# A change to a kernel

A Trainium2 kernel in Tile. Each change is traced through the code before it is run; then its result is given, and at the end why.

## The inputs

From the reference program:

~~~python
D_MODEL = 1024
BATCH = 1
SEQ = 256
DEPTH = 1
GRID_W = 64
CTX_LEN = 256
HGRN_HEADS = 4
HGRN_DK = 128
HGRN_DV = 128
HGRN_W = HGRN_HEADS * HGRN_DK
GLA_HEADS = 4
GLA_DK = 64
GLA_DV = 128
GLA_WK = GLA_HEADS * GLA_DK
GLA_WV = GLA_HEADS * GLA_DV
GLA_GATE_RANK = 16
GLA_GATE_NORMALIZER = 16.0
CHUNK = 64
IN_SIZES = (HGRN_W, HGRN_W, HGRN_W, HGRN_W, HGRN_W,
            GLA_WK, GLA_WK, GLA_WV, GLA_GATE_RANK, GLA_GATE_RANK, GLA_WV,
            D_MODEL, D_MODEL)
IN_DIM = sum(IN_SIZES)
N_EXPERTS = 32
TOP_K = 4
D_EXPERT = 1024
SWIGLU_LIMIT = 7.0
SWIGLU_ALPHA = 1.702
MOE_BLOCK = 256
NORM_EPS = 1e-6
kernel_name = "hybrid_hgrn2_gla_moe_prefix_dit"
_drawn_inputs = setup_inputs
def setup_inputs(seed: int = 0) -> dict:
    key = jax.random.key(seed)
    ks = jax.random.split(key, 27)
    nrm = lambda k, shape, s: jax.random.normal(k, shape, jnp.float32) * s
    gain = lambda k, shape: 1.0 + 0.02 * jax.random.normal(k, shape, jnp.float32)
    D, E, F = D_MODEL, N_EXPERTS, D_EXPERT
    return {
        "x": nrm(ks[0], (BATCH, SEQ, D), 1.0),
        "c": nrm(ks[1], (BATCH, D), 1.0),
        "ctx": nrm(ks[2], (BATCH, CTX_LEN, D), 1.0),
        "c_ctx": nrm(ks[3], (D,), 1.0),
        "w_ada": nrm(ks[4], (DEPTH, D, 6 * D), 0.5 * D ** -0.5),
        "b_ada": nrm(ks[5], (DEPTH, 6 * D), 0.01),
        "g_pre_mix": gain(ks[6], (DEPTH, D)),
        "g_post_mix": gain(ks[7], (DEPTH, D)),
        "g_pre_ffn": gain(ks[8], (DEPTH, D)),
        "g_post_ffn": gain(ks[9], (DEPTH, D)),
        "w_in": nrm(ks[10], (DEPTH, D, IN_DIM), D ** -0.5),
        "hgrn_lb": nrm(ks[11], (DEPTH + 1, 2, HGRN_W), 0.1),
        "hgrn_norm_w": gain(ks[12], (DEPTH, HGRN_DV)),
        "gla_gk_w2": nrm(ks[13], (DEPTH, 2, GLA_GATE_RANK, GLA_WK), GLA_GATE_RANK ** -0.5),
        "gla_gk_b": nrm(ks[14], (DEPTH, 2, GLA_WK), 0.1),
        "gla_norm_w": gain(ks[15], (DEPTH, GLA_DV)),
        "w_up_a": nrm(ks[16], (DEPTH, HGRN_W, D), HGRN_W ** -0.5),
        "w_up_b": nrm(ks[17], (DEPTH, GLA_WV, D), GLA_WV ** -0.5),
        "w_o": nrm(ks[18], (DEPTH, D, D), D ** -0.5),
        "w_router": nrm(ks[19], (DEPTH, D, E), D ** -0.5),
        "b_router": nrm(ks[20], (DEPTH, E), 0.01),
        "w_gate": nrm(ks[21], (DEPTH, E, D, F), D ** -0.5),
        "b_gate": nrm(ks[22], (DEPTH, E, F), 0.01),
        "w_up": nrm(ks[23], (DEPTH, E, D, F), D ** -0.5),
        "b_up": nrm(ks[24], (DEPTH, E, F), 0.01),
        "w_down": nrm(ks[25], (DEPTH, E, F, D), F ** -0.5),
        "b_down": nrm(ks[26], (DEPTH, E, D), 0.01),
    }
def setup_inputs(seed=0):
    import zlib
    import numpy as np
    out = dict(_drawn_inputs(seed))
    spreads = {}
    factors = {'g_post_mix': 4.354,
     'g_post_ffn': 8.0,
     'hgrn_norm_w': 7.767,
     'gla_norm_w': 4.674,
     'b_router': 2.9,
     'b_gate': 8.0,
     'b_up': 8.0,
     'b_down': 8.0}
    for name, (base, spread) in spreads.items():
        noise = np.random.default_rng([zlib.crc32(name.encode()), seed]).standard_normal(out[name].shape)
        drawn = base * np.exp(spread * noise) if base else spread * noise
        out[name] = __import__('jax').numpy.asarray(drawn.astype(out[name].dtype))
    for name, factor in factors.items():
        out[name] = (out[name] * factor).astype(out[name].dtype)
    return out
~~~

## The kernel

This version passes the check below. Parts that the changes do not touch are left out, as marked.

~~~python
from contextlib import ExitStack
import concourse.bass as bass
import concourse.tile as tile
from concourse import mybir
from concourse.masks import make_identity
from concourse._compat import with_exitstack
F32 = mybir.dt.float32
F32R = mybir.dt.float32r
I32 = mybir.dt.int32
BF16 = mybir.dt.bfloat16
U32 = mybir.dt.uint32
AF = mybir.ActivationFunctionType
ALU = mybir.AluOpType
AX = mybir.AxisListType
ENG = mybir.EngineType
PSUM = bass.MemoryType.PSUM
P = 128
D = 1024
KT = D // P
L = 256
T = 512
NB = T // P
EPS = 1e-6
NE = 32
SLOTS = 64
NG = 2
UNIT = 2048
URGENT = 2000
# ... lines 29 to 34 stand in the diff
def kernel_body(
    ctx: ExitStack,
    tc: tile.TileContext,
    x, c, ctx_tok, c_ctx, w_ada, b_ada, g_pre_mix, g_post_mix, g_pre_ffn, g_post_ffn,
    w_in, hgrn_lb, hgrn_norm_w, gla_gk_w2, gla_gk_b, gla_norm_w, w_up_a, w_up_b, w_o,
    w_router, b_router, w_gate, b_gate, w_up, b_up, w_down, b_down,
    out,
    dbg=None,
):
    nc = tc.nc
    dbg = dbg or (lambda name, ap: None)
    def bcast_row(ap, n):
        return bass.AP(tensor=ap.tensor, offset=ap.offset, ap=[[0, P], [1, n]])
    def mm(o, a, b, start, stop):
        nc.tensor.matmul(o, lhsT=a, rhs=b, start=start, stop=stop, skip_group_check=True)
    def mm3(o, a, b, start, stop):
        mm(o, a[0], b[0], start, False)
        mm(o, a[0], b[1], False, False)
        mm(o, a[1], b[0], False, stop)
    def tr(o, i, n=P):
        nc.tensor.transpose(o, i, ident[:n, :n])
    const = ctx.enter_context(tc.tile_pool(name="const", bufs=1, side="left"))
    rings = [ctx.enter_context(tc.tile_pool(name="ring_a", bufs=RING_A, side="left"))]
    slots = [0] * RING_A
    scan_ctx = ExitStack()
    scan = scan_ctx.enter_context(tc.tile_pool(name="scan", bufs=1, side="left"))
    mix_ctx, mid_ctx = ExitStack(), ExitStack()
    mix = mix_ctx.enter_context(tc.tile_pool(name="mix", bufs=1, side="right"))
    mid = mid_ctx.enter_context(tc.tile_pool(name="mid", bufs=1, side="right"))
    ps_ctx = ExitStack()
    pb = ps_ctx.enter_context(tc.tile_pool(name="pb", bufs=3, space=PSUM))
    px = ps_ctx.enter_context(tc.tile_pool(name="px", bufs=2, space=PSUM))
    psc = ps_ctx.enter_context(tc.tile_pool(name="psc", bufs=1, space=PSUM))
    po = ps_ctx.enter_context(tc.tile_pool(name="po", bufs=2, space=PSUM))
    stream = []
    loaded = {}
    at = {"load": 0, "take": 0, "done": 0, "turn": 0}
    def cols(key, w, c0, n=256):
        stream.append((key, w[:, c0:c0 + n].rearrange("(kt p) n -> p kt n", p=P)))
    def rows_(key, w, k0, n):
        stream.append((key, w[k0 * P:(k0 + n) * P, :].rearrange("(kt p) n -> p kt n", p=P)))
    def load_more():
        while at["load"] < min(at["done"] + len(slots), len(stream)):
            key, src = stream[at["load"]]
            pool = rings[slots[at["turn"] % len(slots)]]
            at["turn"] += 1
            t = pool.tile([P, UNIT], F32, name="wt")
            v = t.rearrange("p (k n) -> p k n", k=src.shape[1])
            nc.sync.dma_start(v, src)
            loaded[key] = v
            at["load"] += 1
    def grow(name, n):
        rings.append(ctx.enter_context(tc.tile_pool(name=name, bufs=n, side="left", reuse_waits="tile")))
        slots[:] = [len(rings) - 1] * n + slots[at["turn"] % len(slots):] + slots[:at["turn"] % len(slots)]
        at["turn"] = 0
    def take(key, hold=False):
        assert stream[at["take"]][0] == key, (stream[at["take"]][0], key)
        if not hold:
            at["done"] = at["take"]
        load_more()
        at["take"] += 1
        return loaded.pop(key)
    def both(name, w, c0):
        for h in range(2):
            cols(f"{name}{h}", w, c0 + 256 * h)
    def ada_col(j, h):
        cols(f"ada{j}{h}", w_ada[0], 512 * j + 256 * h)
    later = [(j, h) for j in (6, 7, 8, 9, 4, 5, 10, 11) for h in range(2)]
    spread = {}
    def unit(name, h, w, c0, ada=0):
        cols(f"{name}{h}", w, c0 + 256 * h)
# ... lines 106 to 108 left out
    for i in range(4):
        ada_col(i // 2, i % 2)
        ada_col(2 + i // 2, i % 2)
        stream.append((f"first{i}", w_in[0, 2 * i * P:(2 * i + 2) * P, 0:1024].rearrange("(kt p) n -> p kt n", p=P)))
    for nm, c0, n in (("zb", C_ZB, 2), ("ia", C_IA, 2), ("qkb", C_QB, 1), ("vb", C_VB, 2), ("oga", C_OGA, 1),
                      ("ogb", C_OGB, 0), ("mga0", C_MGA, 0), ("mga1", C_MGA + 512, 0), ("mgb0", C_MGB, 0),
                      ("mgb1", C_MGB + 512, 0)):
        for h in range(2):
            unit(nm, h, w_in[0], c0, n)
    for nm, w in (("upa", w_up_a), ("upb", w_up_b)):
        for h in range(2):
            cols(f"{nm}{h}", w[0], 512 * h, 512)
    for h in range(4):
        cols(f"wo{h}", w_o[0], 256 * h)
# ... lines 123 to 129 stand in the diff
        if e == NE - 1:
            expert_units("u", e)
        if e:
            expert_units("d", e - 1)
        if e < NE - 1:
            expert_units("u", e)
    x_sb = mid.tile([P, 2, D], F32, name="v_a")
    ctx_sb = mid.tile([P, 2, D], F32, name="v_b")
    for dst, src in ((x_sb, x), (ctx_sb, ctx_tok)):
        for t in range(2):
            nc.sync.dma_start(dst[:, t], src[0, t * P:(t + 1) * P, :])
    rows = scan.tile([116, P], F32, name="rows")
    for r0, src in ((84, c), (92, c_ctx.unsqueeze(0)), (0, b_ada), (48, g_pre_mix), (56, g_pre_ffn),
                    (100, g_post_mix), (108, g_post_ffn), (80, gla_gk_b.rearrange("a b n -> a (b n)")),
                    (64, hgrn_lb.rearrange("a b n -> (a b n)").unsqueeze(0))):
        n = src.shape[1] // P
        nc.scalar.dma_start(rows[r0:r0 + n, :], src[0].rearrange("(r n) -> r n", n=P))
    load_more()
    ident = const.tile([P, P], F32, name="ident")
    make_identity(nc, ident)
    ones = scan.tile([P, P], F32, name="ones")
    nc.vector.memset(ones, 1.0)
    half = const.tile([P, 8], F32, name="half")
# ... lines 153 to 159 left out
    iota_s = const.tile([P, SLOTS], F32, name="iota_s")
    nc.gpsimd.iota(iota_s, pattern=[[1, SLOTS]], base=0, channel_multiplier=0,
                   allow_small_or_imprecise_dtypes=True)
    iota_e = iota_s[:, :NE]
    ones_h = const.tile([P, P], BF16, name="ones_h")
    nc.vector.memset(ones_h, 1.0)
    before_h = const.tile([P, P], BF16, name="before_h")
    nc.gpsimd.affine_select(out=before_h, in_=ones_h, pattern=[[1, P]], compare_op=ALU.is_ge, fill=0.0,
                            base=-1, channel_multiplier=-1)
    sel2 = const.tile([P, 2], F32, name="sel2")
    nc.vector.tensor_add(sel2, ident[:, 0:2], ident[:, 32:34])
    nc.vector.tensor_add(sel2, sel2, ident[:, 64:66])
    nc.vector.tensor_add(sel2, sel2, ident[:, 96:98])
# ... lines 173 to 178 left out
    def rsqrt_mean(dst, ss, n):
        nc.vector.tensor_scalar(dst, ss, 1.0 / n, EPS, op0=ALU.mult, op1=ALU.add)
        nc.gpsimd.tensor_tensor(dst, dst, half[:, :dst.shape[1]], op=ALU.pow)
    par_ps = px.tile([P, 4, P], F32, name="px")
    tr(par_ps[:, 0, 0:116], rows, 116)
    par = const.tile([P, 116], F32, name="par")
# ... lines 185 to 188 left out
    cst = scan.tile([P, KT, 32], F32, name="cst")
# ... lines 190 to 195 left out
    c_silu = const.tile([P, KT], F32, name="c_silu")
    nc.vector.tensor_copy(c_silu, cst[:, :, 0])
    one = const.tile([P, 1], F32, name="one")
    nc.vector.memset(one, 1.0)
    xn_t = [scan.tile([P, KT // 2, T], F32, name=nm) for nm in ("lf", "cum")]
    for i in range(4):
        src = (x_sb if i < 2 else ctx_sb)[:, i % 2]
        xn = scan.tile([P, D], F32, name=f"kt2{i % 2}")
        ss = scan.tile([P, 1], F32, name="ss", bufs=4)
        nc.scalar.activation(xn, src, AF.Square, accum_out=ss)
        rs = scan.tile([P, 1], F32, name="rs", bufs=4)
        rsqrt_mean(rs, ss, D)
        nc.vector.tensor_scalar(xn, src, rs, None, op0=ALU.mult)
        for g in range(2):
            pt = px.tile([P, 4, P], F32, name="px")
            for k in range(4):
                tr(pt[:, k], xn[:, (4 * g + k) * P:(4 * g + k + 1) * P])
            dst = xn_t[g][:, :, i * P:(i + 1) * P]
            if g:
                nc.vector.tensor_copy(dst, pt)
            else:
                nc.scalar.copy(dst, pt)
    mod = const.tile([P, 48, 2], F32, name="mod")
    def ada_rows(j, h):
        w = take(f"ada{j}{h}")
        ps = px.tile([P, 512], F32, name="px")
        for k in range(KT):
            g = 32 * (k % 4)
            mm(ps[g:g + 32, 0:256], cst[:, k, :], w[:, k, :], k < 4, k >= 4)
        ar = mix.tile([P, 256], F32, name="ar", bufs=2)
        nc.scalar.copy(ar, ps[:, 0:256])
        return ar
    def ada_cols(j, h):
        ar = ada_rows(j, h)
        pc = px.tile([P, 4, P], F32, name="px")
        for cc in range(2):
            mm(pc[:, cc, 0:2], ar[:, cc * P:(cc + 1) * P], sel2, True, True)
        s = slice(4 * j + 2 * h, 4 * j + 2 * h + 2)
        nc.vector.tensor_tensor(mod[:, s, :], pc[:, 0:2, 0:2], bada_t[:, s].unsqueeze(2).to_broadcast([P, 2, 2]),
                                op=ALU.add)
    def gate_rows(i, ps, dst):
        gc = const.tile([P, KT], F32, name="gc", bufs=2)
        nc.vector.tensor_mul(gc, mod[:, 16 + 24 * i:24 + 24 * i, 0], gains[:, i])
        for g in range(2):
            pg = ps()
            for k in range(4):
                mm(pg[:, k * P:(k + 1) * P], gc[:, 4 * g + k:4 * g + k + 1].to_broadcast([P, P]), ident, True, True)
            nc.scalar.copy(dst[:, g * 512:(g + 1) * 512], pg)
    unfinished = []
    def finish_ada():
        while unfinished:
            j, h, part = unfinished.pop(0)
            pc = px.tile([P, 4, P], F32, name="px")
# ... lines 249 to 252 left out
    def between(key):
# ... lines 254 to 256 left out
            part = mix.tile([P, 256], F32, name="ar", bufs=2)
# ... lines 258 to 261 left out
    def split(src):
        kk, n = src.shape[1:]
        pairs = []
        with tc.high_priority(offset=URGENT):
            for k0 in range(0, kk, kk // 2):
                hi, lo = (mix.tile([P, kk // 2, n], F32R, name=nm, bufs=3) for nm in ("whi", "wlo"))
# ... lines 268 to 280 left out
    for i in range(4):
# ... lines 282 to 287 left out
        for k in range(2 * i, 2 * i + 2):
            for s in range(2):
                src = xn_t[k // 4][:, k % 4, s * L:(s + 1) * L]
# ... lines 291 to 318 left out
    def proj_t(key, both_streams, evac):
        w = split(take(key))
        n = 2 if both_streams else 1
        for m in range(2):
            ps = pb.tile([P, 512], F32, name="pb")
# ... lines 324 to 331 left out
    def proj_m(key, ntok, evac):
        w = split(take(key))
        for t in range(ntok):
            ps = pb.tile([P, 512], F32, name="pb")
# ... lines 336 to 342 left out
    def decays(d, lf, n, kt, kk, q_t, esc, kscale):
# ... lines 344 to 382 left out
        ws = scan.tile([P, 3, n], F32, name=f"ws{n}{d}")
        nc.scalar.activation(ws, wx, AF.Exp, scale=esc)
# ... lines 385 to 395 left out
        for hh in range(2):
# ... lines 397 to 424 left out
    def states(br, n, v):
        gw = 4 // n
        m = P // gw
        res = []
        for d in range(2):
            kt, _, ws = br[d]
            first, second = (0, 1) if d == 0 else (1, 0)
            def keys_t(b):
                pt = px.tile([P, 4, P], F32, name="px")
# ... lines 434 to 462 left out
    def outputs(br, n, v, st, b):
# ... lines 464 to 466 left out
        for d in range(2):
            kt, qt, _ = br[d]
# ... lines 469 to 493 left out
    def readout(hl, o, b, gate):
        sq = scan.tile([P, 4, P], F32, name="ks", bufs=2)
        nc.scalar.activation(sq, o, AF.Square)
        ss = scan.tile([P, 4], F32, name="ss4", bufs=2)
        nc.vector.tensor_reduce(ss, sq, axis=AX.X, op=ALU.add)
        rs = scan.tile([P, 4], F32, name="rs4", bufs=2)
        rsqrt_mean(rs, ss, P)
        y = scan.tile([P, 4, P], F32, name="ks", bufs=2)
        nc.vector.tensor_tensor(y, o, rs.unsqueeze(2).to_broadcast([P, 4, P]), op=ALU.mult)
        nc.vector.tensor_tensor(y, y, gate[:, b].rearrange("p (h v) -> p h v", v=P), op=ALU.mult)
        pt = px.tile([P, 4, P], F32, name="px")
        for h in range(4):
            tr(pt[:, h], y[:, h])
        sl = slice(b * P, (b + 1) * P)
        nc.scalar.copy(hl[:, 0, :, sl], pt)
        nc.vector.tensor_sub(hl[:, 1, :, sl], pt, hl[:, 0, :, sl].bitcast(F32))
# ... lines 510 to 512 left out
    proj_t("qkb0", False, lambda m, o: nc.scalar.activation(q_b[:, m], o, AF.Copy, scale=0.125))
    proj_t("qkb1", True, lambda m, o: nc.scalar.copy(k_b[:, m], o))
    w_r = scan.tile([P, KT * 32], F32, name="w_r").rearrange("p (k n) -> p k n", k=KT)
    nc.scalar.dma_start(w_r, w_in[0, :, C_R:C_R + 32].rearrange("(kt p) n -> p kt n", p=P))
# ... lines 517 to 521 left out
    ps = pb.tile([P, 512], F32, name="pb")
    for s in range(2):
        for k0 in (0, 4):
            for i, part in enumerate((h_hi, h_lo)):
                for k in range(k0, k0 + 4):
                    g = 32 * (k % 4)
                    mm(ps[g:g + 32, s * L:(s + 1) * L], w_r[:, k], part[s][:, k].bitcast(F32),
                       k < 4 and i == 0, k >= 4 and i == 1)
    r_t = scan.tile([P, T], F32, name="r_t")
    nc.scalar.copy(r_t, ps)
    br_b = []
    for d in range(2):
        al = scan.tile([P, 4, T], F32, name="lf")
        ab = scan.tile([P, 4, T], F32, name="cum")
        for g in range(2):
            ps = pb.tile([P, 512], F32, name="pb")
            mm(ps, w2[:, d, g * P:(g + 1) * P], r_t, True, True)
            nc.vector.tensor_scalar(al[:, g], ps, gkb_t[:, 2 * d + g:2 * d + g + 1], None, op0=ALU.add)
        nc.scalar.activation(ab[:, :2], al[:, :2], AF.Abs)
        nc.scalar.activation(ab[:, :2], ab[:, :2], AF.Exp, scale=-1.0)
        nc.scalar.activation(ab[:, :2], ab[:, :2], AF.Ln, bias=1.0)
        nc.vector.scalar_tensor_tensor(al[:, :2], al[:, :2], 0.0, ab[:, :2], op0=ALU.min, op1=ALU.subtract)
# ... lines 544 to 546 left out
    for h in range(2):
        proj_m(f"vb{h}", NB, lambda t, o: nc.scalar.copy(v_b[:, t, h * 256:(h + 1) * 256], o))
# ... lines 549 to 560 left out
    late = ctx.enter_context(tc.tile_pool(name="late", bufs=1, side="left"))
    grow("ring_b", RING_B)
    x1 = late.tile([P, 2, D], F32, name="x1")
    for t in range(2):
        nc.scalar.dma_start(x1[:, t], x[0, t * P:(t + 1) * P, :])
    wr = late.tile([P, KT, NE], F32, name="wr")
    nc.scalar.dma_start(wr, w_router[0].rearrange("(kt p) e -> p kt e", p=P))
    cb = late.tile([P, NE], F32, name="cb")
    nc.scalar.dma_start(cb, bcast_row(b_router[0], NE))
    brows = []
    for bsrc in (b_gate, b_up):
        brow = mix.tile([P, 2, P], F32, name="ar", bufs=2)
# ... lines 573 to 575 left out
    for nm, brow in zip(("bg", "bu"), brows):
        bt = late.tile([P, 256], F32, name=nm)
        pt = px.tile([P, 4, P], F32, name="px")
        for a in range(2):
            tr(pt[:, a], brow[:, a])
        nc.vector.tensor_copy(bt, pt[:, 0:2].rearrange("p a n -> p (a n)"))
        bias_t.append(bt)
    def merge_gate(nm, name):
        dst = mid.tile([P, KT, L], F32, name=name)
        for n in range(2):
            for h in range(2):
                def evac(m, o):
                    nc.scalar.activation(dst[:, 4 * n + 2 * h + m], o, AF.Sigmoid)
                proj_t(f"{nm}{n}{h}", False, evac)
# ... lines 590 to 592 left out
    a2 = late.tile([P, KT], F32, name="a2")
    nc.vector.scalar_tensor_tensor(a2, mod[:, 32:40, 0], 1.0, gffn_t, op0=ALU.add, op1=ALU.mult)
    sh2 = mod[:, 24:32, 0]
    gt1 = late.tile([P, D], F32, name="gt1")
    gate_rows(0, lambda: pb.tile([P, 512], F32, name="pb"), gt1)
    pl = psc.tile([P, 4, P], F32, name="psc")
    for k in range(KT):
        mm(pl[:, 0, :NE], sh2[:, k:k + 1].to_broadcast([P, P]), wr[:, k], k == 0, k == KT - 1)
    nc.vector.tensor_add(cb, cb, pl[:, 0, :NE])
    nc.vector.tensor_tensor(wr, wr, a2.unsqueeze(2).to_broadcast([P, KT, NE]), op=ALU.mult)
    def logits(pl, src, n):
        pt = px.tile([P, 2, 2, P], F32, name="px")
        for k in range(2):
            for t in range(2):
                tr(pt[:, k, t], src[:, t, (2 * n + k) * P:(2 * n + k + 1) * P])
        tt = mix.tile([P, 2, 2, P], F32, name="tt")
        nc.scalar.copy(tt[:, 0], pt[:, 0])
        nc.vector.tensor_copy(tt[:, 1], pt[:, 1])
        for k in range(2):
            for t in range(2):
                mm(pl[:, t, :NE], tt[:, k, t], wr[:, 2 * n + k], n + k + t == 0, n + k + t == 5)
# ... lines 614 to 619 stand in the diff
    m_lo = mix.tile([P, KT, L], F32R, name="h_lo0")
    for i, (mg, y) in enumerate(((mga, y_a), (mgb, y_b))):
        for n in range(2):
            w = split(take(f"up{'ab'[i]}{n}"))
            for m in range(4):
                ps = pb.tile([P, 512], F32, name="pb")
                o = ps[:, :L]
                c_ = slice(m * P, (m + 1) * P)
                for k in range(4):
                    mm3(o, (w[k][0][:, c_], w[k][1][:, c_]), (y[:, 0, k], y[:, 1, k]), k == 0, k == 3)
                k = 4 * n + m
                with tc.high_priority(offset=URGENT):
                    nc.vector.tensor_mul(mg[:, k], mg[:, k], o)
                    if i:
                        nc.vector.tensor_add(mga[:, k], mga[:, k], mg[:, k])
                        nc.scalar.copy(m_hi[:, k], mga[:, k])
                        nc.vector.tensor_sub(m_lo[:, k], mga[:, k], m_hi[:, k].bitcast(F32))
# ... lines 637 to 646 stand in the diff
            s = slice(t * P, (t + 1) * P)
# ... lines 648 to 677 stand in the diff
        nc.vector.max_index(idx[:, t], top[:, t], lg[:, t])
    idf = mix.tile([P, 2, 4], F32, name="idf")
    nc.vector.tensor_copy(idf, idx[:, :, 0:4])
    hit = mix.tile([P, 8, NE], F32, name="ar", bufs=2)
# ... lines 682 to 688 stand in the diff
    mm(pp[:, 0, :NE], before_h, sel[:, 0], True, True)
    mm(pp[:, 1, :NE], ones_h, sel[:, 0], True, False)
    mm(pp[:, 1, :NE], before_h, sel[:, 1], False, True)
    mm(pp[:, 2, :NE], ones_h, sel[:, 0], True, False)
    mm(pp[:, 2, :NE], ones_h, sel[:, 1], False, True)
    pos = late.tile([P, 2, NE], F32, name="pos")
    nc.vector.scalar_tensor_tensor(pos, pp[:, 0:2, :NE], 1000.0, sel, op0=ALU.add, op1=ALU.mult)
    nc.vector.tensor_scalar(pos, pos, -1000.0, None, op0=ALU.add)
    s_first = late.tile([P, D], F32, name="gt1")[:, :2 * NG * SLOTS].rearrange("p (t e s) -> p t e s", t=2, e=NG)
# ... lines 698 to 730 stand in the diff
            src = pos[:, t, e0:e0 + n]
            if off:
                sh = moe.tile([P, n], F32, name="shp" + tag, bufs=2)
                nc.vector.tensor_scalar(sh, src, float(-off), None, op0=ALU.add)
                src = sh
# ... lines 736 to 744 stand in the diff
                mm(pg[:, j], xn2[:, t, k * P:(k + 1) * P], s[:, t], t == 0, t == 1)
        for j in range(4):
# ... lines 747 to 753 stand in the diff
    def values(ap, lo, hi, more_engines=()):
        return {en: nc.values_load(ap, engines=(en,), min_val=lo, max_val=hi,
                                   skip_runtime_bounds_check_because="made of comparisons")
                for en in (ENG.PE, ENG.Activation, ENG.DVE) + more_engines}
    def released():
        at["done"] = at["take"]
# ... lines 760 to 765 stand in the diff
                for q in range(P // ns):
                    mm(ps[q * ns:(q + 1) * ns, :n], x_(k), w[:, k % 2, q * n:(q + 1) * n], k == 0, k == KT - 1)
            if f"{nm}{e}" in ("g0", "u0"):
                released()
            if j == 1 and between:
# ... lines 771 to 777 stand in the diff
        return sb
    def turned(dst, sb, i, e):
        c = sb.shape[1] // P
        q = KT // c
        pt = qt_.tile([P, 4, P], F32, name="qt_")[:, :c]
        for cc in range(c):
            tr(pt[:, cc], sb[:, cc * P:(cc + 1) * P])
        b = bias_t[i].rearrange("p (e q c) -> p e c q", q=q, c=c)[:, e]
        nc.vector.tensor_tensor(dst.rearrange("p (c q s) -> p c q s", c=c, q=q),
                                pt.rearrange("p c (q s) -> p c q s", q=q),
                                b.unsqueeze(3).to_broadcast([P, c, q, P // q]), op=ALU.add)
    def gate(g, sb, e):
        turned(g, sb, 0, e)
        nc.vector.tensor_scalar(g, g, 7.0, None, op0=ALU.min)
        sg = moe.tile([P, 512], F32, name="sg")[:, :g.shape[1]]
        nc.scalar.activation(sg, g, AF.Sigmoid, scale=1.702)
        nc.vector.tensor_mul(g, g, sg)
    def up(dst, u, g, sb, e):
# ... lines 796 to 833 stand in the diff
        e = x_.e
        if e == 0:
            return
        for arm in tc.Switch(x_.tiles, 3):
            if arm == 0:
                continue
            ns = SLOTS // 2 if arm == 1 else SLOTS
            g = g_more[e % 2][:, :D * ns // P]
            xt = x_more[:, :, :, :ns]
# ... lines 843 to 897 stand in the diff
        x_.g = moe.tile([P, 512], F32, name="g")
        gate(x_.g, x_.gs, x_.e)
    def finish_up(x_, u):
        x_.u = u
        up(x_.u, x_.u, x_.g, x_.us, x_.e)
    last = None
    for e in range(NE):
        cur = Expert()
        cur.e = e
        i = e % NG
        if i == 0 and e:
            s4, xt4 = ahead
# ... lines 910 to 973 stand in the diff
def kernel(**inputs):
    import numpy as _np
    import concourse.bacc as _bacc
    import concourse.tile as _tile
    from concourse import mybir as _mybir
    from concourse.bass_utils import run_bass_kernel_spmd as _run
    nc = _bacc.Bacc("TRN2", target_bir_lowering=False, num_devices=1)
    arrays, args = {}, []
    for name in _INS:
        a = _np.ascontiguousarray(inputs[name])
        arrays[f"in_{name}_dram"] = a
        args.append(nc.dram_tensor(f"in_{name}_dram", a.shape, _mybir.dt.from_np(a.dtype),
                                   kind="ExternalInput").ap())
    args.append(nc.dram_tensor("out_0_dram", (1, 256, 1024), _mybir.dt.float32, kind="ExternalOutput").ap())
# ... lines 988 to 991 left out
~~~

## The check

Each version is built for the chip and then run in the instruction-level simulator with its race detector on. The run must end, and the outputs must be finite and agree with the reference within bounds. A version can fail by a data race, a semaphore race, a deadlock, NaN or inf, wrong values, a read of memory that it has not written, or a refusal by the build. The simulator fills memory that was never written with NaN and refuses most reads of bytes that still belong to an earlier tile. Tile gives a tile its slot at its first write; tiles of one tag take their slots in the order in which the code first writes them, while other ready work may be reordered; a deadlock over slots is found when the kernel is built.

## Change 1, to the kernel above

~~~diff
--- before.py
+++ after.py
@@ -29,6 +29,8 @@
 RING_A = 4
 RING_B = 8
 RING_C = 5
+RING_D = 1
+REST = 12
 C_ZB, C_IA, C_OGA, C_QB, C_VB, C_R, C_OGB, C_MGA, C_MGB = (
     1024, 1536, 2048, 2560, 3072, 3584, 3616, 4128, 5152)
 @with_exitstack
@@ -123,7 +125,10 @@
     def expert_units(nm, e):
         w = {"g": w_gate, "u": w_up, "d": w_down}[nm]
         for k in range(4):
-            rows_(f"{nm}{e}{k}", w[0, e], 2 * k, 2)
+            if nm == "d" and e == NE - 1:
+                cols(f"{nm}{e}{k}", w[0, e], 256 * k)
+            else:
+                rows_(f"{nm}{e}{k}", w[0, e], 2 * k, 2)
     for e in range(NE + 1):
         if e < NE:
             expert_units("g", e)
@@ -614,6 +619,10 @@
     pl = psc.tile([P, 4, P], F32, name="psc")
     for n in range(4):
         logits(pl, x1, n)
+    sx = late.tile([P, 2], F32, name="sx")
+    for t in range(2):
+        sq = mix.tile([P, D], F32, name="whi", bufs=3)
+        nc.scalar.activation(sq, x1[:, t], AF.Square, accum_out=sx[:, t:t + 1])
     lgx = late.tile([P, 2, NE], F32, name="lgx")
     nc.vector.tensor_copy(lgx, pl[:, 0:2, :NE])
     m_hi = mix.tile([P, KT, L], F32R, name="h_hi0")
@@ -637,10 +646,11 @@
     mid_ctx.close()
     grow("ring_c", RING_C)
     mo = xn2 = late.tile([P, 2, D], F32, name="xn2")
-    mss = late.tile([P, 2, 4], F32, name="mss")
+    sums = late.tile([P, 3, 2, 4], F32, name="sums")
     pl = psc.tile([P, 4, P], F32, name="psc")
     for n in range(4):
         w = split(take(f"wo{n}"))
+        nn = slice(n * 256, (n + 1) * 256)
         for t in range(2):
             ps = pb.tile([P, 512], F32, name="pb")
             o = ps[:, :256]
@@ -648,30 +658,38 @@
             for k in range(KT):
                 mm3(o, (m_hi[:, k, s], m_lo[:, k, s]), w[k], k == 0, k == KT - 1)
             with tc.high_priority(offset=URGENT):
-                nc.vector.tensor_mul(mo[:, t, n * 256:(n + 1) * 256], o, gt1[:, n * 256:(n + 1) * 256])
+                nc.vector.tensor_mul(mo[:, t, nn], o, gt1[:, nn])
                 sq = mix.tile([P, 256], F32, name="ar", bufs=2)
-                nc.scalar.activation(sq, o, AF.Square, accum_out=mss[:, t, n:n + 1])
+                nc.scalar.activation(sq, o, AF.Square, accum_out=sums[:, 0, t, n:n + 1])
+                sq = mix.tile([P, 256], F32, name="ar", bufs=2)
+                nc.scalar.activation(sq, mo[:, t, nn], AF.Square, accum_out=sums[:, 1, t, n:n + 1])
+                sq = mix.tile([P, 256], F32, name="ar", bufs=2)
+                nc.vector.scalar_tensor_tensor(sq, mo[:, t, nn], 1.0, x1[:, t, nn], op0=ALU.mult, op1=ALU.mult,
+                                               accum_out=sums[:, 2, t, n:n + 1])
             if n and t == 0:
                 logits(pl, mo, n - 1)
     logits(pl, mo, 3)
-    ss = const.tile([P, 2], F32, name="ss2", bufs=2)
-    nc.vector.tensor_reduce(ss, mss, axis=AX.X, op=ALU.add)
+    ssum = late.tile([P, 3, 2], F32, name="ssum")
+    nc.vector.tensor_reduce(ssum, sums, axis=AX.X, op=ALU.add)
     rs = const.tile([P, 2], F32, name="rs2", bufs=2)
-    rsqrt_mean(rs, ss, D)
-    ss2 = const.tile([P, 2], F32, name="ss2", bufs=2)
+    rsqrt_mean(rs, ssum[:, 0], D)
+    rs2 = const.tile([P, 2], F32, name="rs2", bufs=2)
+    nc.vector.tensor_mul(rs2, ssum[:, 1], rs)
+    nc.vector.scalar_tensor_tensor(rs2, ssum[:, 2], 2.0, rs2, op0=ALU.mult, op1=ALU.add)
+    nc.vector.tensor_mul(rs2, rs2, rs)
+    nc.vector.tensor_add(rs2, rs2, sx)
+    rsqrt_mean(rs2, rs2, D)
     for t in range(2):
-        nc.vector.scalar_tensor_tensor(x1[:, t], mo[:, t], rs[:, t:t + 1], x1[:, t], op0=ALU.mult, op1=ALU.add)
-        nc.scalar.activation(xn2[:, t], x1[:, t], AF.Square, accum_out=ss2[:, t:t + 1])
-    rs2 = const.tile([P, 2], F32, name="rs2", bufs=2)
-    rsqrt_mean(rs2, ss2, D)
+        nc.scalar.activation(mo[:, t], mo[:, t], AF.Copy, scale=rs[:, t:t + 1])
+        (nc.vector, nc.gpsimd)[t].tensor_tensor(x1[:, t], mo[:, t], x1[:, t], op=ALU.add)
     dbg("x1", x1)
-    lg = mix.tile([P, 2, NE], F32, name="lg")
+    lg = late.tile([P, 2, NE], F32, name="lg")
     for t in range(2):
         nc.vector.scalar_tensor_tensor(lgx[:, t], pl[:, t, :NE], rs[:, t:t + 1], lgx[:, t], op0=ALU.mult, op1=ALU.add)
         nc.vector.scalar_tensor_tensor(lg[:, t], lgx[:, t], rs2[:, t:t + 1], cb, op0=ALU.mult, op1=ALU.add)
         nc.scalar.activation(xn2[:, t], x1[:, t], AF.Copy, scale=rs2[:, t:t + 1])
     dbg("lg", lg)
-    top = mix.tile([P, 2, 8], F32, name="top")
+    top = late.tile([P, 2, 8], F32, name="top")
     idx = mix.tile([P, 2, 8], U32, name="idx")
     for t in range(2):
         nc.vector.max(top[:, t], lg[:, t])
@@ -682,7 +700,7 @@
     nc.vector.tensor_tensor(hit, iota_e.unsqueeze(1).to_broadcast([P, 8, NE]),
                             idf.rearrange("p t k -> p (t k)").unsqueeze(2).to_broadcast([P, 8, NE]),
                             op=ALU.is_equal)
-    sel = mix.tile([P, 2, NE], BF16, name="sel")
+    sel = late.tile([P, 2, NE], BF16, name="sel")
     with nc.allow_low_precision("zeros and ones"):
         nc.vector.tensor_reduce(sel, hit.rearrange("p (t k) e -> p t e k", k=4), axis=AX.X, op=ALU.add)
     pp = psc.tile([P, 4, P], F32, name="psc")
@@ -698,33 +716,20 @@
     for t in range(2):
         nc.vector.tensor_tensor(s_first[:, t], iota_s.unsqueeze(1).to_broadcast([P, NG, SLOTS]),
                                 pos[:, t, 0:NG].unsqueeze(2).to_broadcast([P, NG, SLOTS]), op=ALU.is_equal)
-    more = late.tile([1, NE], I32, name="more")
-    more_f = late.tile([1, 2, NE], F32, name="more_f")
-    rest = late.tile([1, 1], I32, name="rest")
-    for i, n in enumerate((SLOTS, 3 * SLOTS // 2)):
-        nc.vector.tensor_scalar(more_f[:, i], pp[0:1, 2, :NE], float(n), None, op0=ALU.is_gt)
-    nc.vector.tensor_add(more, more_f[:, 0], more_f[:, 1])
-    nc.vector.tensor_scalar(more_f[:, 0, 1:], pp[0:1, 2, 1:NE], float(2 * SLOTS), None, op0=ALU.is_gt)
-    nc.vector.tensor_reduce(rest, more_f[:, 0], axis=AX.X, op=ALU.max)
-    wgt = late.tile([P, 2, NE], F32, name="wgt")
-    wsum = mix.tile([P, 2], F32, name="wsum")
-    nc.vector.tensor_tensor(wgt, lg, top[:, :, 0:1].to_broadcast([P, 2, NE]), op=ALU.subtract)
-    nc.scalar.activation(wgt, wgt, AF.Exp)
-    nc.vector.tensor_mul(wgt, wgt, sel)
-    nc.vector.tensor_reduce(wsum, wgt, axis=AX.X, op=ALU.add)
-    nc.vector.reciprocal(wsum, wsum)
-    nc.vector.tensor_tensor(wgt, wgt, wsum.unsqueeze(2).to_broadcast([P, 2, NE]), op=ALU.mult)
-    dbg("wgt", wgt)
+    n_tok = late.tile([1, NE], F32, name="n_tok")
+    nc.vector.tensor_copy(n_tok, pp[0:1, 2, :NE])
     dbg("pos", pos)
     ps_ctx.close()
     mix_ctx.close()
     ctx.enter_context(tc.manual_schedule())
     moe = ctx.enter_context(tc.tile_pool(name="moe", bufs=1, side="right"))
-    qg = ctx.enter_context(tc.tile_pool(name="qg", bufs=1, space=PSUM))
-    qt_ = ctx.enter_context(tc.tile_pool(name="qt_", bufs=2, space=PSUM))
+    qa = ctx.enter_context(tc.tile_pool(name="qa", bufs=1, space=PSUM))
+    q_ = ctx.enter_context(tc.tile_pool(name="q_", bufs=2, space=PSUM))
     qx = ctx.enter_context(tc.tile_pool(name="qx", bufs=1, space=PSUM))
-    qc = ctx.enter_context(tc.tile_pool(name="qc", bufs=2, space=PSUM))
-    acc = moe.tile([P, 2, D], F32, name="acc")
+    qt_ = ctx.enter_context(tc.tile_pool(name="qt_", bufs=1, space=PSUM))
+    grow("ring_d", RING_D)
+    load_more()
+    acc = qa.tile([P, 2, D], F32, name="acc")
     def one_hot(e0, n, off, ns, tag):
         s = moe.tile([P, 2, n, SLOTS], F32, name="oh" + tag, bufs=1 if tag else 2)[:, :, :, :ns]
         for t in range(2):
@@ -736,9 +741,11 @@
             nc.vector.tensor_tensor(s[:, t], iota_s[:, :ns].unsqueeze(1).to_broadcast([P, n, ns]),
                                     src.unsqueeze(2).to_broadcast([P, n, ns]), op=ALU.is_equal)
         return s
-    def gather(xt, s, r, bank="qx"):
+    def bank():
+        return q_.tile([P, 512], F32, name="q")
+    def gather(xt, s, r, pg):
         n, ns = s.shape[2:]
-        pg = qx.tile([P, 4, NG, SLOTS], F32, name=bank)[:, :, :n, :ns]
+        pg = pg.rearrange("p (k n s) -> p k n s", k=4, n=NG)[:, :, :n, :ns]
         for j in range(4):
             k = 4 * r + j
             for t in range(2):
@@ -747,7 +754,7 @@
             k = 4 * r + j
             nc.scalar.activation(xt[:, k], pg[:, j], AF.Identity, scale=a2[:, k:k + 1], bias=sh2[:, k:k + 1])
     have = {}
-    def wts(key):
+    def held(key):
         if key not in have:
             have[key] = take(key, hold=True)
         return have[key]
@@ -760,6 +767,15 @@
         load_more()
     def products(ps, x_, nm, e, ns, wts, between=None):
         n = D * ns // P
+        if wts is not held:
+            return wts(ps, x_, nm, e)
+        if nm == "d" and e == NE - 1:
+            for q in range(P // ns):
+                for h in range(n // 256):
+                    w = wts(f"{nm}{e}{(q * n) // 256 + h}")
+                    for k in range(KT):
+                        mm(ps[q * ns:(q + 1) * ns, h * 256:(h + 1) * 256], x_(k), w[:, k], k == 0, k == KT - 1)
+            return
         for j in range(4):
             w = wts(f"{nm}{e}{j}")
             for k in range(2 * j, 2 * j + 2):
@@ -771,7 +787,7 @@
                 between()
     def hidden(i, xt, e, wts, tag="", between=None):
         ns = xt.shape[2]
-        ps = qg.tile([P, 512], F32, name="q" + "gu"[i])
+        ps = bank()
         products(ps, lambda k: xt[:, k], "gu"[i], e, ns, wts, between)
         sb = moe.tile([P, 512], F32, name="gus" + tag)[:, :D * ns // P]
         nc.scalar.copy(sb, ps[:, :D * ns // P])
@@ -796,38 +812,49 @@
         turned(u, sb, 1, e)
         nc.vector.tensor_scalar(u, u, 7.0, -7.0, op0=ALU.min, op1=ALU.max)
         nc.vector.scalar_tensor_tensor(dst, u, 1.0, g, op0=ALU.add, op1=ALU.mult)
-    def weighted(s, e):
+    def turn_slots(s, e):
         ns = s.shape[2]
-        pw = moe.tile([P, 2, P], F32, name="pw")
-        for t in range(2):
-            nc.vector.tensor_scalar(pw[:, t].rearrange("p (q s) -> p q s", s=ns),
-                                    s[:, t].unsqueeze(1).to_broadcast([P, P // ns, ns]),
-                                    wgt[:, t, e:e + 1], None, op0=ALU.mult)
-        return pw
-    def slots_first(pw, tag=""):
         pt = qt_.tile([P, 4, P], F32, name="qt_")
         for t in range(2):
-            tr(pt[:, t], pw[:, t])
-        pws = moe.tile([P, 2, P], F32, name="pws" + tag)
-        nc.scalar.copy(pws, pt[:, 0:2])
-        return pws
-    def down(act, e, wts, tag="", between=None):
+            for q in range(P // ns):
+                mm(pt[q * ns:(q + 1) * ns, t], s[:, t], ident, True, True)
+        for t in range(2):
+            for q in range(P // ns):
+                mm(pt[q * ns:(q + 1) * ns, 2, 0:1], s[:, t], wgt[:, t, e:e + 1], t == 0, t == 1)
+        return pt
+    def slots_first(s, e, tag="", exact=True):
+        pt = turn_slots(s, e)
+        st = moe.tile([P, 2, P], F32 if tag else F32R, name="st" + tag)
+        nc.scalar.copy(st, pt[:, 0:2])
+        ws = moe.tile([P, 1], F32, name="ws" + tag)
+        nc.vector.tensor_copy(ws, pt[:, 2, 0:1])
+        return st, ws
+    def down(act, e, wts, ws, tag="", between=None):
         n = act.shape[1]
-        py = qx.tile([P, 512], F32, name="qy")
+        py = bank()
         a = act.rearrange("p (c q s) -> p c q s", c=n // P, q=D // n)
         products(py, lambda k: a[:, k % (n // P), k // (n // P)], "d", e, P * n // D, wts, between)
-        y = moe.tile([P, 512], F32, name="y" + tag)[:, :n]
-        nc.scalar.copy(y, py[:, :n])
-        return y
-    def scatter(y, pws):
-        n = y.shape[1]
+        ws = ws()
+        if tag:
+            y = moe.tile([P, 512], F32, name="y" + tag)[:, :n]
+            nc.scalar.activation(y, py[:, :n], AF.Copy, scale=ws[:, 0:1])
+            return [y]
+        hi, lo = (moe.tile([P, 512], F32R, name=nm) for nm in ("y_hi", "y_lo"))
+        nc.scalar.activation(hi, py, AF.Copy, scale=ws[:, 0:1])
+        nc.vector.scalar_tensor_tensor(lo, py, ws[:, 0:1], hi.bitcast(F32), op0=ALU.mult, op1=ALU.subtract)
+        return [hi, lo]
+    def scatter(ys, st):
+        n = ys[0].shape[1]
         ns = P * n // D
-        for t in range(2):
-            for q in range(P // ns):
-                pc = qc.tile([P, 512], F32, name="qc")[:, :n]
-                mm(pc, pws[q * ns:(q + 1) * ns, t], y[q * ns:(q + 1) * ns, :], True, True)
-                sl = acc[:, t, q * n:(q + 1) * n]
-                nc.vector.tensor_tensor(sl, pc, sl, op=ALU.add)
+        if ns == SLOTS:
+            order = [[(t, 0), (t, 1)] for t in range(2)]
+        else:
+            order = [[(0, 0), (0, 2), (1, 1), (1, 3)], [(0, 1), (0, 3), (1, 0), (1, 2)]]
+        for group in order:
+            for y in ys:
+                for t, q in group:
+                    r = slice(q * ns, (q + 1) * ns)
+                    mm(acc[:, t, q * n:(q + 1) * n], st[r, t], y[r], False, True)
     g_more = [moe.tile([P, 512], F32, name=f"g_more{i}") for i in range(2)]
     x_more = moe.tile([P, KT, 1, SLOTS], F32, name="x_more")
     def overflow(x_, step):
@@ -843,55 +870,70 @@
             if step != 1:
                 s = one_hot(e, 1, SLOTS, ns, "o")
             if step == 2:
-                pws = slots_first(weighted(s[:, :, 0], e), "o")
-                scatter(down(g, e, wts, "o"), pws)
+                st, ws = slots_first(s[:, :, 0], e, "o")
+                scatter(down(g, e, held, lambda: ws, "o"), st)
                 continue
             if step == 0:
                 for r in range(2):
-                    gather(xt, s, r, ("qx", "qy")[r])
-            sb = hidden(step, xt[:, :, 0], e, wts, "o")
+                    gather(xt, s, r, qx.tile([P, 512], F32, name="qx"))
+            sb = hidden(step, xt[:, :, 0], e, held, "o")
             if step == 0:
                 gate(g, sb, e)
             else:
                 up(g, moe.tile([P, 512], F32, name="yo")[:, :g.shape[1]], g, sb, e)
-    def all_the_rest():
+    def all_the_rest(g):
         v = values(rest, 0, 1, (ENG.SP,))
         src = dict(g=w_gate, u=w_up, d=w_down)
-        def again(key):
-            w = rings[1].tile([P, 2, D], F32, name="wt")
-            k0 = 2 * P * int(key[-1])
-            nc.sync.dma_start(w, src[key[0]][0, int(key[1:-1]), k0:k0 + 2 * P, :].rearrange("(kt p) n -> p kt n", p=P))
-            return w
+        buf = late.tile([P, D], F32, name="gt1")
+        def again(ps, x_, nm, e):
+            for k in range(KT):
+                nc.sync.dma_start(buf, src[nm][0, e, k * P:(k + 1) * P, :])
+                for q in range(2):
+                    mm(ps[q * SLOTS:(q + 1) * SLOTS], x_(k), buf[:, q * 512:(q + 1) * 512], k == 0, k == KT - 1)
         for arm in tc.Switch(v, 2):
             if arm == 0:
                 continue
             for e in range(NE):
                 for off in range(2 * SLOTS if e else SLOTS, L, SLOTS):
                     s = one_hot(e, 1, off, SLOTS, "o")
-                    pws = slots_first(weighted(s[:, :, 0], e), "o")
+                    st, ws = slots_first(s[:, :, 0], e, "o")
                     for r in range(2):
-                        gather(x_more, s, r, ("qx", "qy")[r])
-                    g = g_more[0]
+                        gather(x_more, s, r, qx.tile([P, 512], F32, name="qx"))
                     gate(g, hidden(0, x_more[:, :, 0], e, again, "o"), e)
-                    up(g, g_more[1], g, hidden(1, x_more[:, :, 0], e, again, "o"), e)
-                    scatter(down(g, e, again, "o"), pws)
+                    up(g, moe.tile([P, 512], F32, name="yo"), g, hidden(1, x_more[:, :, 0], e, again, "o"), e)
+                    scatter(down(g, e, again, lambda: ws, "o"), st)
     s4, xt4 = s_first, moe.tile([P, KT, NG, SLOTS], F32, name="xt", bufs=2)
     for r in range(2):
-        gather(xt4, s4, r, ("qx", "qy")[r])
-    bd = [moe.tile([NE, 512], F32, name=nm) for nm in ("y", "u")]
+        gather(xt4, s4, r, qx.tile([P, 512], F32, name="qx") if r else bank())
+    bd = [g[:NE] for g in g_more]
     for h in range(2):
         nc.scalar.dma_start(bd[h], b_down[0, :, h * 512:(h + 1) * 512])
-    wt_ps = qx.tile([P, 512], F32, name="qx")
-    for t in range(2):
-        tr(wt_ps[:NE, t * P:(t + 1) * P], wgt[:, t])
-    wt_t = moe.tile([NE, 2, P], F32, name="wt_t")
-    nc.vector.tensor_copy(wt_t, wt_ps[:NE, 0:256].rearrange("p (t n) -> p t n", t=2))
+    more = late.tile([1, NE], I32, name="more")
+    more_f = late.tile([1, 2, NE], F32, name="more_f")
+    rest = late.tile([1, 1], I32, name="rest")
+    for i, n in enumerate((SLOTS, 3 * SLOTS // 2)):
+        nc.vector.tensor_scalar(more_f[:, i], n_tok, float(n), None, op0=ALU.is_gt)
+    nc.vector.tensor_add(more, more_f[:, 0], more_f[:, 1])
+    nc.vector.tensor_scalar(more_f[:, 0, 1:], n_tok[:, 1:], float(2 * SLOTS), None, op0=ALU.is_gt)
+    nc.vector.tensor_reduce(rest, more_f[:, 0], axis=AX.X, op=ALU.max)
+    wgt = late.tile([P, 2, NE], F32, name="wgt")
+    wsum = late.tile([P, 2], F32, name="wsum")
+    nc.vector.tensor_tensor(wgt, lg, top[:, :, 0:1].to_broadcast([P, 2, NE]), op=ALU.subtract)
+    nc.scalar.activation(wgt, wgt, AF.Exp)
+    nc.vector.tensor_mul(wgt, wgt, sel)
+    nc.vector.tensor_reduce(wsum, wgt, axis=AX.X, op=ALU.add)
+    nc.vector.reciprocal(wsum, wsum)
+    nc.vector.tensor_tensor(wgt, wgt, wsum.unsqueeze(2).to_broadcast([P, 2, NE]), op=ALU.mult)
+    dbg("wgt", wgt)
+    wt_t = x_more.rearrange("p k n s -> p (k n s)")[:NE, 0:2 * P].rearrange("p (t n) -> p t n", t=2)
     def start_acc():
+        pt = qt_.tile([P, 4, P], F32, name="qt_")
+        for t in range(2):
+            tr(pt[:NE, t], wgt[:, t])
+        nc.vector.tensor_copy(wt_t, pt[:NE, 0:2])
         for t in range(2):
             for h in range(2):
-                pc = qc.tile([P, 512], F32, name="qc")
-                mm(pc, wt_t[:, t], bd[h], True, True)
-                nc.vector.tensor_copy(acc[:, t, h * 512:(h + 1) * 512], pc)
+                mm(acc[:, t, h * 512:(h + 1) * 512], wt_t[:, t], bd[h], True, True)
     class Expert:
         pass
     def finish_gate(x_):
@@ -910,64 +952,84 @@
         cur.s, xt = s4[:, :, i], xt4[:, :, i]
         if e:
             cur.tiles = values(more[0:1, e:e + 1], 0, 2)
-        if last:
-            last.pw = weighted(last.s, last.e)
-        if i == 0 and e + NG < NE:
-            ahead = [one_hot(e + NG, NG, 0, SLOTS, "")]
-        cur.gs = hidden(0, xt, e, wts, between=(lambda: finish_up(last, moe.tile([P, 512], F32, name="u"))) if last else None)
+        cur.gs = hidden(0, xt, e, held, between=(lambda: finish_up(last, moe.tile([P, 512], F32, name="u"))) if last else None)
         def after_gate():
-            last.pws = slots_first(last.pw)
+            last.st, last.ws = slots_first(last.s, last.e)
             finish_gate(cur)
         def after_down():
             if last:
-                scatter(last.y, last.pws)
+                scatter(last.y, last.st)
             else:
                 finish_gate(cur)
             if e + NG - i < NE:
                 if i == 0:
                     ahead.append(moe.tile([P, KT, NG, SLOTS], F32, name="xt", bufs=2))
-                gather(ahead[1], ahead[0], i)
+                gather(ahead[1], ahead[0], i, qx.tile([P, 512], F32, name="qx"))
+            elif i == 0:
+                gate_rows(1, bank, gt2)
             if not last:
                 start_acc()
         if e == NE - 1:
             break
+        if e == NE - 2:
+            gt2 = moe.tile([P, D], F32, name="xt", bufs=2)
         overflow(cur, 0)
         released()
         if last:
-            last.y = down(last.u, last.e, wts, between=after_gate)
+            last.y = down(last.u, last.e, held, lambda: last.ws, between=after_gate)
             overflow(last, 2)
             released()
-        cur.us = hidden(1, xt, e, wts, between=after_down)
+        if i == 0 and e + NG < NE:
+            ahead = [one_hot(e + NG, NG, 0, SLOTS, "")]
+        cur.us = hidden(1, xt, e, held, between=after_down)
         overflow(cur, 1)
         released()
+        if e == REST:
+            all_the_rest(g_more[1 - e % 2])
         last = cur
-    gt2 = moe.tile([P, D], F32, name="xt", bufs=2)
-    cur.us = hidden(1, xt, e, wts, between=after_gate)
-    def after_up():
-        finish_up(cur, late.tile([P, D], F32, name="gt1")[:, :512])
-        gate_rows(1, lambda: qc.tile([P, 512], F32, name="qc"), gt2)
-    def before_end():
-        scatter(last.y, last.pws)
-        cur.pws = slots_first(weighted(cur.s, cur.e))
+    cur.us = hidden(1, xt, e, held, between=after_gate)
     overflow(cur, 0)
     overflow(cur, 1)
-    last.y = down(last.u, last.e, wts, between=after_up)
+    released()
+    fin = late.tile([P, D], F32, name="gt1")
+    def after_up():
+        finish_up(cur, fin[:, :512])
+    last.y = down(last.u, last.e, held, lambda: last.ws, between=after_up)
+    pt = turn_slots(cur.s, e)
+    st = fin[:, 512:768].rearrange("p (t n) -> p t n", t=2)
+    nc.scalar.copy(st, pt[:, 0:2])
+    ws = const.tile([P, 1], F32, name="ws")
+    nc.vector.tensor_copy(ws, pt[:, 2, 0:1])
+    w = [held(f"d{e}{n}") for n in range(4)]
     overflow(last, 2)
-    cur.y = down(cur.u, cur.e, wts, between=before_end)
+    scatter(last.y, last.st)
     overflow(cur, 2)
-    scatter(cur.y, cur.pws)
-    all_the_rest()
-    dbg("acc", acc)
-    ss = const.tile([P, 2], F32, name="ss2", bufs=2)
+    ss = const.tile([P, 2, 4], F32, name="ss4")
     rs = const.tile([P, 2], F32, name="rs2", bufs=2)
     res = rings[slots[at["turn"] % len(slots)]].tile([P, 2, D], F32, name="wt")
-    for t in range(2):
-        nc.scalar.activation(res[:, t], acc[:, t], AF.Square, accum_out=ss[:, t:t + 1])
-        nc.vector.tensor_mul(acc[:, t], acc[:, t], gt2)
-    rsqrt_mean(rs, ss, D)
-    for t in range(2):
-        nc.vector.scalar_tensor_tensor(res[:, t], acc[:, t], rs[:, t:t + 1], x1[:, t], op0=ALU.mult, op1=ALU.add)
-        nc.sync.dma_start(out[0, t * P:(t + 1) * P, :], res[:, t])
+    a = cur.u.rearrange("p (c q s) -> p c q s", c=4, q=2)
+    for n in range(4):
+        ps = bank()
+        for k in range(KT):
+            r = slice(SLOTS * (k % 2), SLOTS * (k % 2 + 1))
+            mm(ps[r, :256], a[:, k % 4, k // 4], w[n][:, k], k < 2, k >= KT - 2)
+        y = moe.tile([P, 512], F32, name="g")[:, 256 * (n % 2):256 * (n % 2 + 1)]
+        nc.scalar.activation(y, ps[:, :256], AF.Copy, scale=ws[:, 0:1])
+        nn = slice(256 * n, 256 * (n + 1))
+        for t in range(2):
+            mm(acc[:, t, nn], st[:, t], y, False, True)
+        for t in range(2):
+            sq = moe.tile([P, 512], F32, name="sg")[:, :256]
+            nc.scalar.activation(sq, acc[:, t, nn], AF.Square, accum_out=ss[:, t, n:n + 1])
+            nc.vector.tensor_mul(res[:, t, nn], acc[:, t, nn], gt2[:, nn])
+    nc.vector.tensor_reduce(rs, ss, axis=AX.X, op=ALU.add)
+    rsqrt_mean(rs, rs, D)
+    for h in range(2):
+        for t in range(2):
+            hh = slice(512 * h, 512 * (h + 1))
+            nc.vector.scalar_tensor_tensor(res[:, t, hh], res[:, t, hh], rs[:, t:t + 1], x1[:, t, hh],
+                                           op0=ALU.mult, op1=ALU.add)
+            (nc.sync, nc.scalar)[t].dma_start(out[0, t * P:(t + 1) * P, hh], res[:, t, hh])
 _INS = ["x", "c", "ctx", "c_ctx", "w_ada", "b_ada", "g_pre_mix", "g_post_mix", "g_pre_ffn", "g_post_ffn",
         "w_in", "hgrn_lb", "hgrn_norm_w", "gla_gk_w2", "gla_gk_b", "gla_norm_w", "w_up_a", "w_up_b", "w_o",
         "w_router", "b_router", "w_gate", "b_gate", "w_up", "b_up", "w_down", "b_down"]
~~~

### Trace

1. Hunks in order.
- Constants: `RING_D = 1`, `REST = 12`.
- `expert_units`: expert 31's down weights are loaded by columns.
- `sx`: two Square passes over x1 into tag "whi".
- Mixer loop: `sums` [P,3,2,4], three "ar" tiles per trip.
- Norm algebra: `rs2` comes from sums; `mo` is scaled in place; GpSimd does one add; `lg`, `top`, `sel` move to `late`.
- Routing: `n_tok` is copied out of PSUM, and `more`, `rest`, `wgt` are computed later.
- PSUM pools: qa, q_, qx, qt_; ring_d; `acc` moves to PSUM.
- `gather`, `products`, `turn_slots`, `slots_first`, `down`, `scatter` are rewritten.
- `all_the_rest` moves to e=12 with one `buf` in tag "gt1".
- The expert loop and tail: bias start, `gt2`, column-wise last down, output by halves.

2. Weight stream. At e=31 the stream pushes g31, u31, d30, and at e=32 it pushes d31. Takes at the end are g31, u31, d30, then `held(f"d{e}{n}")`. The order agrees. A column unit is [P,8,256], that is 2048 elements, which equals UNIT. After `released()` behind u30, 16 units remain and 18 slots exist, so no load waits on an unread one. `res` then asks for the next ring slot, whose tile is older than those 16. Closed.

3. Is the new square root argument right? The row is x + rs·mo, so its sum of squares is sx + 2·rs·Σ(mo·x) + rs²·Σmo². The code forms `ssum[:, 1]*rs`, adds `2.0*ssum[:, 2]`, multiplies by rs and adds sx. That matches, taking `accum_out` as a sum, as the tensor's use demands; the combining rule of that accumulator is not printed. `sx` reads x1 before the adds change it. `logits(pl, mo, 3)` stands before the in-place `nc.scalar.activation(mo[:, t], mo[:, t], AF.Copy, ...)`, and Tile's tracking orders that write after the transposes. xn2 overwrites mo only after the add that reads it. GpSimd sees SBUF only.

4. Tags "whi" and "ar". The new sq is 4096 bytes, equal to a [P,4,256] half. Three "ar" tiles share two slots, with writers ACT, ACT, DVE; no reader holds one, so each is free after its writer. No cycle follows.

5. PSUM total: acc 8 KiB is 4 banks, q 2, qx 1, qt_ 1, making 8. It fits exactly.

6. SBUF in bytes at the expert stage, small tiles taken at 32.
- Rings: 18·8192 = 147456.
- late: x1 and xn2 16384, gt1 4096, wr, bg, bu 3072, the rest about 2112, about 25664 in all.
- moe: xt 8192, oh 2048, oho 512, shp 64, gus, guso, g, sg, u 10240, st, sto 2048, ws 64, y_hi, y_lo, yo 6144, g_more 4096, x_more 2048, so 35456.
- const: printed tiles about 2464.

The sum is about 211040 against about 208 KiB (the Trainium skill's SBUF page gives 224 less 16 for descriptor scratch). About 1.8 KiB is left. No const tiles stand in left-out lines. It closes on what is printed, with a thin margin.

7. Does acc keep its partial sums? `start_acc` issues four matmuls with start True, one per bank, over 128 output partitions, at e=0 inside `after_down`. The first scatter comes at e=1, and overflow returns for e=0. Every later write into acc has start False, so bits set by the first group persist, and no other tile lies in those banks. The rest path at e=12 is also later. Good.

8. Row tiles in one bank. The Trainium skill's PSUM page warns that two row tiles must not write one bank at the same time. In the 64-slot case hi then lo go (t,0) at row 0 into bank 2t and (t,1) at row 64 into bank 2t+1: each bank keeps one row tile. In the 32-slot case the first group covers banks 0,1,2,3 from rows 0,64,32,96; the second begins with (0,1), bank 0, row 32. Row tile 32 was occupied by (1,1), issued after (0,0) and of equal length; matmuls complete in issue order, so (0,0) has ended. The 32-row and 64-row scatters of one expert are separated by full-K products. No overlap is shown.

9. `turn_slots`: at ns=64, outputs go to partitions 0–63 and 64–127, matching the column tile. Column `2, 0:1` starts at t=0 for each q and adds at t=1; start clears only q's quadrants, and the two copies beside it are already final. The transposed one-hot is exact in F32R, and `lo` keeps the remainder of y; `py` is the only PSUM tensor input of that DVE instruction.

10. `ws()` is called after products. `after_gate` sets `last.ws` inside those products; for e=30 it was set in `hidden(1, ..., between=after_gate)` on the last expert. Every value exists before its use. The one_hot at even e now follows the down that reads the old pair's s, so two "oh" slots suffice: pair 3 is written at e=4 after e=3's `turn_slots`.

11. Tag "q" with two slots at e=30: hidden's ps is open, then `gate_rows(1, bank, gt2)` takes two banks in turn. Does the second need the open one? If slots rotated strictly, ps would be read only later in program order and PE would stick. Tile's scheduler is described as allocating from a free pool, and the first gate bank is freed by `nc.scalar.copy(dst..., pg)`, which waits on nothing later. It goes through under that rule. The gathers and turns inside other open products use qx and qt_ instead.

12. `gt2` is an xt tile at e=30; its slot held pair 14, last read by hidden(1) of e=29. The name is bound before `after_down` runs.

13. Rest path: `1 - e % 2` gives g_more[1], while expert 12's overflow gate sits in g_more[0] until e=13. x_more is past its step 1 use. `buf` reuses gt1 after s_first's last reader at e=2. `wt_t` and `bd` in x_more and g_more are read at e=0, before any overflow.

14. Tail: even k goes to partitions 0–63, odd k to 64–127, starts at k<2. With `st` replicated over q, the K=128 matmul adds both halves. `overflow(cur, 2)` takes column units d31: h=0 is finished before h=1 clears its bits. ACT and DVE reads of acc beside the next n's write share a bank within one tensor, and Tile serializes these. Each acc column is final for n before the square reads it, and `res` is complete before the output DMAs.

15. Weighing: no certain fault was found. The riskiest new access is gate_rows' second bank beside the open hidden ps, closed by the copy of pg that frees the other slot; next come the SBUF margin and the accumulating scatter, which `start_acc` closes. The forecast is a pass.

Verdict before the run: it passes the check (chance of passing: 75 in 100).

### Result

The version failed with a data race.

~~~text
PsumBankConflict: PSUM bank conflict (core 0): PE WRITE(acc_4034) and the earlier PE WRITE(acc_4034) both use PSUM bank 0, partitions 0-31, and nothing orders them: the earlier instruction is PE instruction #2838 and engine PE is only synchronized with PE instructions through #2837. PSUM collision: two Tensor Engine matmuls from different row tiles (stationary operands at SBUF partitions 0 and 32, tiling mode 32x128) write the same PSUM bank quadrant (partitions 0-127 and 0-127) without ordering. The PE array runs different row tiles of one tiling mode concurrently; on trn2 this is NRT error 1004 (PSUM_COLLISION) at 4 or more fp32 columns per matmul and silently wrong sums at 1-2 columns.
Prior Instruction I-5299 :  PE Matmult wait:S[Activation_49]>=315 out=[dt.float32@acc_4034_set:[[2048, 128], [1, 256]]] in=[dt.float32@yo_5297_set:[[512, 32], [1, 256]], dt.float32@sto_5260_set:[[256, 32], [1, 128]]] start_tensor_calc=False stop_tensor_calc=True tile_size=(32, 128) tile_position=(0, 0) 
Current Instruction I-5303 :  PE Matmult out=[dt.float32@acc_4034_set+256:[[2048, 128], [1, 256]]] in=[dt.float32@yo_5297_set+16384:[[512, 32], [1, 256]], dt.float32@sto_5260_set+8192:[[256, 32], [1, 128]]] start_tensor_calc=False stop_tensor_calc=True tile_size=(32, 128) tile_position=(32, 0) 
~~~

## Trying a fix

Step 8 closes this case wrongly. The prior write I-5299 and the current write I-5303 both belong to a 32-slot overflow `scatter`: y is [128, 256], so `order` issues (0,0) from rows 0-31 into columns 0-255 of bank 0, then four matmuls later (0,1) from rows 32-63 into columns 256-511 of that bank. Row tiles 0 and 32 run concurrently, and (1,1) on rows 32-63 waits for nothing on rows 0-31. The `else` order in `scatter` set it off; the same pairing recurs in banks 1, 2 and 3. A repair must give each bank one row tile. Placing the four y blocks in a zeroed [128, 512] tile lets rows 0-63 serve bank 2t and rows 64-127 bank 2t+1, as with 64 slots, without a dummy matmul or a wait.

~~~diff
--- before.py
+++ after.py
@@ -837,6 +837,12 @@
         ws = ws()
         if tag:
-            y = moe.tile([P, 512], F32, name="y" + tag)[:, :n]
-            nc.scalar.activation(y, py[:, :n], AF.Copy, scale=ws[:, 0:1])
+            y = moe.tile([P, 512], F32, name="y" + tag)
+            ns = P * n // D
+            if ns < SLOTS:
+                nc.vector.memset(y, 0.0)
+            for q in range(P // ns):
+                r = slice(q * ns, (q + 1) * ns)
+                c0 = q * n % 512
+                nc.scalar.activation(y[r, c0:c0 + n], py[r, :n], AF.Copy, scale=ws[r, 0:1])
             return [y]
         hi, lo = (moe.tile([P, 512], F32R, name=nm) for nm in ("y_hi", "y_lo"))
@@ -847,8 +853,5 @@
         n = ys[0].shape[1]
         ns = P * n // D
-        if ns == SLOTS:
-            order = [[(t, 0), (t, 1)] for t in range(2)]
-        else:
-            order = [[(0, 0), (0, 2), (1, 1), (1, 3)], [(0, 1), (0, 3), (1, 0), (1, 2)]]
+        order = [[(t, 0), (t, 1)] for t in range(2)]
         for group in order:
             for y in ys:
~~~

Every `scatter` now uses 64-row tiles, rows 0-63 only in banks 0 and 2, rows 64-127 only in banks 1 and 3. The replicated one-hot times the zero halves adds nothing, so the sums stay right. `yo` already has 512 columns, so no space is added. The small new risk is the partition-sliced copies; the larger one is a later fault, since the run stopped in an overflow arm with later experts and the tail unseen. Chance of passing: 75 in 100.

The patched version passed the check.

The run confirms that one row tile per bank in `scatter` satisfies the check; the patched version was not run on a chip. It cures the fault. The words "must give each bank one row tile" were too strict: a wait between the two row tiles would also order them. Given up are the four concurrent 32-row tiles: two 64-row tiles remain, half of each 32-slot block is zeros, and a memset and sliced copies are added. The two hunks were tested only together. No other printed place needs the same repair.

## Why change 1 failed

The deciding rule is that queue order does not order different row tiles of one tiling mode that write the same quadrant of one bank; the Trainium skill's PSUM page leaves that to software. The kernel before the change gave each matmul its own `qc` tile, and DVE added it into `acc` in SBUF. For a chip the overlap is unclear: `(1, 1)` occupies row tile 32 between the pair, and whether the writes then meet was not run.

The trace in hindsight. Step 8 is the false step. It worked out the banks correctly and cited the warning, then closed with "matmuls complete in issue order, so (0,0) has ended". Completion in program order says that `(0, 0)` ends before `(1, 1)` ends. It does not say that `(0, 1)` starts writing only after `(0, 0)` has ended. That was an assumption about row-tile occupancy and equal lengths, not synchronization. `acc` is one tile, Tile gives two TensorE accesses to it queue order only, and nothing printed in `scatter` puts a wait between its matmuls.

The same step passed neighbouring 32-row and 64-row scatters because of "full-K products" in between. That premise is false for expert 30: the tail runs `overflow(last, 2)` and then `scatter(last.y, last.st)`, with no products between the two scatters. In the patched version both use the same 64-row tile in each bank, so the question does not arise for this pair. The message speaks of row tiles of one tiling mode, so it does not show that the old pair, of two modes, would have failed.

To carry over. When accumulation moves from one PSUM tile per matmul into a shared tile, list for each bank the start rows of the stationary operands that write it. Two different row tiles of one tiling mode that write the same quadrant of a bank need a wait or an explicit drain between them, or separate banks; a few matmuls issued between them are not shown to be synchronization.
